# A change to a kernel

A Trainium2 kernel in Tile. Each change is traced through the code before it is run; then its result is given, and at the end why.

## The inputs

From the reference program:

~~~python
D_MODEL = 1024
BATCH = 1
SEQ = 4096
DEPTH = 1
DEC_BATCH = 8
DEC_SEQ = 8
PAST_LEN = 4096
PAGE_SIZE = 128
HEAD_DIM = 64
ATTN_HEADS = D_MODEL // 128
KV_HEADS = max(1, ATTN_HEADS // 4)
Q_PER_KV = ATTN_HEADS // KV_HEADS
ATTN_DIM = ATTN_HEADS * HEAD_DIM
KV_DIM = KV_HEADS * HEAD_DIM
WINDOW = 128
ATTN_BLOCK = WINDOW
MEM_HEADS = 4
MEM_DIM = MEM_HEADS * HEAD_DIM
N_MEM = 256
CONV_DIM = D_MODEL - ATTN_DIM - MEM_DIM
CONV_W = 3
CONV_BUF = CONV_W - 1
MIX_DIM = CONV_DIM + ATTN_DIM + MEM_DIM
IN_DIM = 4 * CONV_DIM + 2 * ATTN_DIM + 2 * KV_DIM + 2 * MEM_DIM
RMS_EPS = 1e-6
kernel_name = "hymba_conv_swa_sink_memxattn_step"
_drawn_inputs = setup_inputs
def setup_inputs(seed: int = 0) -> dict:
    key = jax.random.key(seed)
    ks = jax.random.split(key, 20)
    f32 = jnp.float32
    nrm = lambda k, shp, sc: jax.random.normal(k, shp, f32) * sc
    return {
        "x_prompt": nrm(ks[0], (BATCH, SEQ, D_MODEL), 1.0),
        "x_sample": nrm(ks[1], (DEC_BATCH, DEC_SEQ, D_MODEL), 1.0),
        "mem_prompt": nrm(ks[2], (BATCH, N_MEM, D_MODEL), 1.0),
        "cache_win_k": nrm(ks[3], (DEPTH, DEC_BATCH, WINDOW, KV_HEADS, HEAD_DIM), 1.0),
        "cache_win_v": nrm(ks[4], (DEPTH, DEC_BATCH, WINDOW, KV_HEADS, HEAD_DIM), 1.0),
        "state_conv": nrm(ks[5], (DEPTH, DEC_BATCH, CONV_BUF, CONV_DIM), 1.0),
        "cache_mem_k": nrm(ks[6], (DEPTH, DEC_BATCH, N_MEM, MEM_HEADS, HEAD_DIM), 1.0),
        "cache_mem_v": nrm(ks[7], (DEPTH, DEC_BATCH, N_MEM, MEM_HEADS, HEAD_DIM), 1.0),
        "norm_pre": 1.0 + nrm(ks[8], (DEPTH, D_MODEL), 0.05),
        "norm_post": 1.0 + nrm(ks[9], (DEPTH, D_MODEL), 0.05),
        "norm_mem": 1.0 + nrm(ks[10], (DEPTH, D_MODEL), 0.05),
        "w_in": nrm(ks[11], (DEPTH, D_MODEL, IN_DIM), D_MODEL ** -0.5),
        "conv_w": nrm(ks[12], (DEPTH, CONV_W, CONV_DIM), CONV_W ** -0.5),
        "attn_sinks": nrm(ks[13], (DEPTH, ATTN_HEADS), 0.5),
        "w_mem_kv": nrm(ks[14], (DEPTH, D_MODEL, 2 * MEM_DIM), D_MODEL ** -0.5),
        "w_out": nrm(ks[15], (DEPTH, MIX_DIM, D_MODEL), MIX_DIM ** -0.5),
    }
def setup_inputs(seed=0):
    import zlib
    import numpy as np
    out = dict(_drawn_inputs(seed))
    spreads = {}
    factors = {'attn_sinks': 8.0}
    for name, (base, spread) in spreads.items():
        noise = np.random.default_rng([zlib.crc32(name.encode()), seed]).standard_normal(out[name].shape)
        drawn = base * np.exp(spread * noise) if base else spread * noise
        out[name] = jnp.asarray(drawn.astype(out[name].dtype))
    for name, factor in factors.items():
        out[name] = (out[name] * factor).astype(out[name].dtype)
    return out
~~~

## The kernel

This version passes the check below. Parts that the changes do not touch are left out, as marked.

~~~python
from contextlib import ExitStack
import concourse.bass as bass
import concourse.tile as tile
from concourse import mybir
from concourse.masks import make_identity
from concourse._compat import with_exitstack
F32 = mybir.dt.float32
F32R = mybir.dt.float32r
U8 = mybir.dt.uint8
AF = mybir.ActivationFunctionType
ALU = mybir.AluOpType
AX = mybir.AxisListType
P = 128
D = 1024
KT = D // P
KH = KT // 2
HD = 64
NS = 64
NB = 8
NT = 4096 + NS
HW = 416
BW = 2 * HW
NBLK = NT // BW
RG = 104
RJ = BW // RG
CT = 256
# ... lines 27 to 29 left out
NEG = -3.0e38
PRODUCTS = (("A11", "B11"), ("S2", "T2"), ("A12", "B21"), ("S3", "T3"), ("S1", "T1"), ("A22", "T4"), ("S4", "B22"))
NP_ = len(PRODUCTS)
# ... lines 33 to 39 stand in the diff
def hybrid_layer(ctx: ExitStack, tc: tile.TileContext, a: dict):
    nc = tc.nc
    TE, V, S, G, DMA = nc.tensor, nc.vector, nc.scalar, nc.gpsimd, nc.sync
    const = ctx.enter_context(tc.tile_pool(name="const", bufs=1))
# ... lines 44 to 67 stand in the diff
    tp = [pool(own, f"t{n}") for n in range(3)]
    rp = [pool(own, f"r{n}") for n in range(4)]
    early = ExitStack()
    wp.append(pool(early, "w5"))
# ... lines 72 to 74 left out
    def ring(pools):
        order = list(pools)
        def next_():
            order.append(order.pop(0))
            return order[-1]
        next_.order = order
# ... lines 81 to 95 stand in the diff
        return x_of().tile([P, KH, HW], F32, tag="x", name=name)
    def store(dst, src):
        G.dma_start(dst, src)
# ... lines 99 to 109 left out
    def load_raw(key, o, queue=DMA):
        b, g, q, _ = key
# ... lines 112 to 117 left out
    def fill(key):
        split_w(key, raws.pop(key))
    def fill_sum(key):
        b, g, q, o = key
        w = split_w(key, raws[key] if o == "S2" else raws.pop(key))
        t = wd[GROUPS[g][q], o] = tc.dram_tile([P, 2, 512], F32, name=f"wd{g}_{q}{o}")
        store(t, f(w))
    def sums(b, g, q):
        r = {o: raws.pop((b, g, q, o)) for o in ("A11", "A21", "A22")}
        G.tensor_tensor(r["A22"], r["A21"], r["A22"], op=ALU.add)
        G.tensor_tensor(r["A21"], r["A11"], r["A21"], op=ALU.subtract)
        V.tensor_tensor(r["A11"], r["A22"], r["A11"], op=ALU.subtract)
        raws[b, g, q, "S1"], raws[b, g, q, "S3"], raws[b, g, q, "S2"] = r["A22"], r["A21"], r["A11"]
    def last_sum(b, g, q):
        t = raws.pop((b, g, q, "A12"))
        V.tensor_tensor(t, t, raws.pop((b, g, q, "S2")), op=ALU.subtract)
# ... lines 134 to 148 stand in the diff
        return gpre[:, kk : kk + 1]
    def x_scale(b, o):
        x, half = xs[b, o], int(o[2]) - 1
        for k in range(KH):
            V.scalar_tensor_tensor(x[:, k], x[:, k], gain_of(o, k), rows[b][:, half * HW : (half + 1) * HW], op0=ALU.mult, op1=ALU.mult)
    def x_gain(b, o):
# ... lines 155 to 157 left out
    def x_sum(b, o):
        x, y, to = {"T1": ("B12", "B11", None), "T3": ("B22", "B12", "B12"), "T2": ("B22", "T1", "B11"), "T4": ("B21", "T2", "B21")}[o]
        t = raw_x(f"x{b}{o}") if to is None else xs[b, to]
        V.tensor_tensor(t, xs[b, x], xs[b, y], op=ALU.subtract)
        xs[b, o] = t
    SLOT = {h: i for i, (_, h) in enumerate(PRODUCTS)}
    operand = {}
# ... lines 165 to 172 stand in the diff
        for k in range(KH):
# ... lines 174 to 181 stand in the diff
        if g < 0:
            queue.dma_start(t[:NS], a["x_s"])
            queue.dma_start(t[NS:RG], a["x_p"][: RG - NS, :])
# ... lines 185 to 192 left out
    def row_factors(b):
        r = factors.pop(b)
        G.tensor_scalar(r[:RG, 0:RJ], r[:RG, 0:RJ], 1.0 / D, EPS, op0=ALU.mult, op1=ALU.add)
        G.tensor_tensor(r[:RG, 0:RJ], r[:RG, 0:RJ], mhalf[:RG, 0:RJ], op=ALU.pow)
        G.dma_start(rowd[b].rearrange("(i p) -> p i", p=RG), r[:RG, 0:RJ])
    def row_spread(b, queue=DMA):
        rows[b] = rbp.tile([P, BW], F32, tag="rb", name=f"rb{b}")
        queue.dma_start(rows[b], rowd[b].partition_broadcast(P))
    def z_rows(b, z):
        z = z.rearrange("p a b n -> p a (b n)")
        w = z.shape[1]
        V.tensor_tensor(z, z, rows[b].unsqueeze(1).to_broadcast([P, w, BW]), op=ALU.mult)
    def flat(z):
# ... lines 206 to 241 stand in the diff
            us_of.append(tiny.tile([P, NB, 10], F32, tag="us", name=f"us{ct}", bufs=2))
            DMA.dma_start(us_of[ct][:, :, 0:2], a["convst"][ct])
    def finish_conv(b, ct, z1, z2):
        zc, zg, zh, zb = flat(z1[:, 0]), flat(z1[:, 1]), flat(z2[:, 0]), flat(z2[:, 1])
# ... lines 246 to 259 stand in the diff
                V.tensor_copy(ub[:, 0:2], ub_prev[ct])
            V.tensor_tensor(ub[:, 2:], zc[:, ns:], zh[:, ns:], op=ALU.mult)
            ub_prev[ct] = tiny.tile([P, 2], F32, tag=f"tail{ct}", name=f"tail{b}_{ct}", bufs=2)
# ... lines 263 to 310 stand in the diff
                if (b, g) == (0, 0):
                    continue
                s0 = at[b, g, 0]
                qs = range(len(GROUPS[g]))
                if b == 0 or (b, g) == (1, 0):
# ... lines 316 to 330 stand in the diff
                        keys = [(b, g, q, o) for q in qs]
                        if o[0] == "S":
# ... lines 333 to 354 stand in the diff
            for t, o in ((s(5, 2), "B11"), (s(5, 4), "T2"), (s(5, 4), "B21"), (s(5, 6), "T3"),
                         (at[b, 0, 0], "T1"), (at[b, 0, 1], "T4"), (at[b, 0, 2], "B22")):
                job_at(t, lambda b=b, o=o: x_split(b, o))
# ... lines 358 to 370 stand in the diff
        sink, nsink = (keep.tile([P, 8], F32, name=n) for n in ("sink", "nsink"))
        third["sink"], third["nsink"] = sink, nsink
        wmask = third["wmask"] = keep.tile([P, 2, P], U8, name="wmask")
# ... lines 374 to 377 left out
        third["pre"] = right.enter_context(tc.tile_pool(name="pre", bufs=1, side="right"))
        third["parts"] = third["pre"].tile([P, 12, CT], F32, tag="q", name="mparts").rearrange("p (a b) n -> p a b n", a=6)
        third["parts"] = third["parts"].rearrange("p a b n -> p a (b n)")
        third["mrows"] = third["pre"].tile([P, 4, P + CT], F32, tag="k", name="mrows").rearrange("p a n -> p (a n)")
        third["mem"] = mem_stack.enter_context(tc.tile_pool(name="mem", bufs=3, side="right"))
# ... lines 383 to 391 left out
        third[k] = xm, wm
# ... lines 393 to 398 left out
        S.activation(t, t, AF.Square, accum_out=mss[:, i : i + 1])
# ... lines 400 to 405 left out
            third["acc"] = [third["ps"].tile([P, 512], F32, tag="m", name=f"mem_acc{m}") for m in range(2)]
        xm, wm = third.pop(k)
        xs, wl = (third["parts"][:, 2 * (k % 3) + i].bitcast(F32R) for i in range(2))
        xs = xs.rearrange("p (a n) -> p a n", a=2)
# ... lines 410 to 414 left out
        V.tensor_tensor(wl, wm, f(wh), op=ALU.subtract)
# ... lines 416 to 419 left out
        k, xs, wh, wl = third.pop("sum")
# ... lines 421 to 427 left out
            V.tensor_scalar(o, third["acc"][m], mss[:, 2 * m : 2 * m + 1], None, op0=ALU.mult)
# ... lines 429 to 432 left out
        t = third["ps"].tile([P, 512], F32, tag="m", name="mkt").rearrange("p (j m k) -> p j m k", j=2, m=2)
# ... lines 434 to 443 left out
    def first_chunk():
        mem_stack.close()
        third["place"] = pool(right, "place", side="right").tile([P, KT, CT], F32, name="mix0")
        third["work"] = mem_stack.enter_context(tc.tile_pool(name="work", bufs=4, side="right"))
        chunk_load(0)
        chunk = chunks[0]
# ... lines 450 to 453 left out
    def plan_third():
        n0 = at[NBLK - 1, 0, 3]
        third_at = lambda n, fn: pieces_at.setdefault(n0 + n, []).append(fn)
# ... lines 457 to 464 left out
        for i in range(4):
            load_at(n0 + 2 * i, lambda i=i: mem_rows(i))
            job_at(n0 + 2 * i + 2, lambda i=i: mem_row_sums(i))
# ... lines 468 to 481 stand in the diff
    def x1_slot(s):
# ... lines 483 to 489 stand in the diff
        w, raw = x1_slot(j), wo_raw.pop(j)
        wo[k][h] = w
        S.copy(w[:, 0], raw)
        V.tensor_tensor(w[:, 1], raw, f(w[:, 0]), op=ALU.subtract)
    def product(w, h, bank, first, last, more):
# ... lines 495 to 501 stand in the diff
    def evict(p, acc, z1, z2):
        c = acc[:, : z2.shape[1], :HW]
        h = lambda z, half: z[:, :, half]
        add = lambda dst, other: V.tensor_tensor(dst, c, other, op=ALU.add)
# ... lines 506 to 546 left out
    def spare(*names):
        for n in names:
            if n[0] == "z":
                yield zp[int(n[1])].tile([P, 2, 2, HW], F32, tag="z", name="nat").rearrange("p a b n -> p (a b n)")
            else:
                yield xp[int(n[1])].tile([P, KH, HW], F32, tag="x", name="nat").rearrange("p k n -> p (k n)")
    pieces_at, ends_at, zs_of = {}, {}, {}
    chunks = {}
# ... lines 555 to 579 stand in the diff
    def step(i):
        b, g, p = steps[i]
        plain = (b, g) == (0, 0)
# ... lines 583 to 589 stand in the diff
        else:
            (wo_, xo), c, begin, end = PRODUCTS[p], "AYAYZYZ"[p], p in (0, 1, 4), True
        if begin:
            zs_of.setdefault("acc", {})[c] = accumulator(f"c{b}_{g}_{p}")
        acc = zs_of["acc"][c]
# ... lines 595 to 601 left out
        for fn in jobs[half:]:
# ... lines 603 to 607 left out
        if plain and end:
            S.copy(zs_of[b, g][p % 2 == 0][:, :, (p - 4) // 2], acc[:, :, :HW])
        elif not plain:
            evict(p, acc, *zs_of[b, g])
# ... lines 612 to 618 stand in the diff
        for o in ("A11", "A22"):
            for q in range(2):
                load_raw((0, 0, q, o), o)
            if o == "A11":
                x_load(0, "B12")
        plan_ends()
        plan_start()
# ... lines 626 to 647 stand in the diff
        psa.close()
        ps = {tag: ctx.enter_context(tc.tile_pool(name=f"ps{tag}", bufs=1 if tag == "pv" else 2, space=bass.MemoryType.PSUM))
              for tag in ("s", "t", "z", "pv")}
        vp = ctx.enter_context(tc.tile_pool(name="vp", bufs=5, side="right"))
        yp = ctx.enter_context(tc.tile_pool(name="yp", bufs=2, side="right"))
        bq = att.enter_context(tc.tile_pool(name="bq", bufs=1))
        places = {tag: att.enter_context(tc.tile_pool(name=tag, bufs=1 if tag == "yn" else 2))
                  for tag in ("sm", "p", "yn", "pt", "pv")}
        keys = att.enter_context(tc.tile_pool(name="keys", bufs=1))
        places["xpt"] = att.enter_context(tc.tile_pool(name="xpt", bufs=2))
        bp = {"k": keys, "vT": att.enter_context(tc.tile_pool(name="vT", bufs=1)), "q": bq}
        mixp = att.enter_context(tc.tile_pool(name="mixp", bufs=1))
        late = att.enter_context(tc.tile_pool(name="late", bufs=1))
        third["gpost"] = late.tile([P, D], F32, name="gpost")
        third["spare"] = late.tile([P, 2, 512], F32R, name="parts")
# ... lines 663 to 671 stand in the diff
            return third["ps"].tile([P, 512], F32, tag="m", name=name)
        if tag == "pv":
            return ps[tag].tile([P, 2, 512], F32, tag=tag, name=name)[:, 0]
        return ps[tag].tile([P, 512], F32, tag=tag, name=name)
    def work(shape, tag, name):
        if ps is None:
            return third["work"].tile(shape, F32, tag="u", name=name)
        return places[tag].tile(shape, F32, tag=tag, name=name)
    class Pipe:
        def __init__(self):
            self.waiting, self.due, self.t = [], {}, 0
        def add(self, pair):
            left, right, both = pair
            self.waiting += [(left, None), (right, both)]
        def start(self):
            values, transposes, factors = self.due.pop(self.t, ([], [], []))
            at = lambda n: self.due.setdefault(self.t + n, ([], [], []))
            if self.waiting:
                unit, both = self.waiting.pop(0)
# ... lines 691 to 700 left out
        def drain(self):
            while self.waiting or self.due:
# ... lines 703 to 710 left out
    class Chunk:
# ... lines 712 to 715 left out
        def pool(self, tag):
            return third["pre"] if self.c == 0 or self.c % 2 else bp[tag]
# ... lines 718 to 762 left out
        def cross_pair(self, j, band_values):
            c, pts = self.c, [[], []]
            def both():
# ... lines 766 to 771 left out
                gate = self.mix[:, 2 + j, :]
                V.tensor_tensor(gate, gate, o, op=ALU.mult)
            return *(self.cross_unit(2 * j + hh, pts[hh]) for hh in range(2)), both
        def cross_unit(self, h, pts):
# ... lines 776 to 782 stand in the diff
                    TE.matmul(s[:, i, :], q[:, i * P : i * P + P], third["mk"][:, part, h, :], start=part == 0, stop=part == 1)
            V.tensor_reduce(mx[:, :nb], s, axis=AX.X, op=ALU.max)
            V.tensor_scalar(nm[:, :nb], mx[:, :nb], -SCALE, None, op0=ALU.mult)
# ... lines 786 to 825 left out
        def window_unit(self, i, kvh, steps):
# ... lines 827 to 829 left out
            for half in range(2):
                s = psum("s", f"ws{b}_{kvh}_{half}")
                s3 = s.rearrange("p (h k) -> p h k", h=2)
                for hh in range(2):
                    for part in range(2):
                        TE.matmul(s3[:, hh, :], self.q[:, 4 + 2 * (2 * half + hh) + kvh, i * P : i * P + P],
# ... lines 836 to 854 stand in the diff
            yield 1
            t = psum("t", f"wt{b}_{kvh}")
# ... lines 857 to 869 left out
    def chunk_load(c):
        if c < NCH:
            chunks[c] = Chunk(c)
            chunks[c].load_queries() if c == 2 else chunks[c].load_keys()
            chunks[c].load_keys() if c == 2 else chunks[c].load_queries()
    def transpose_to(dst, srcs, name):
        t = psum("t", name)
        off = 0
        for s_, r in srcs:
# ... lines 879 to 884 stand in the diff
        km, (p, on, pt) = big[:, 0:8].rearrange("p (a b) n -> p a b n", a=2), (big[:, i] for i in (8, 9, 10))
        qb = big[:, 11].rearrange("p (j b c) -> p j b c", j=2, b=nb)
        vm = (mixp, yp)[bh].tile([P, KT, CT], F32, tag="mix", name=f"svm{bh}", bufs=1).rearrange("p (a b) n -> p a b n", a=2)
# ... lines 888 to 898 left out
        s = psum("s", f"sms{bh}")[:, :256]
        for b in range(nb):
# ... lines 901 to 907 stand in the diff
        V.reciprocal(rd[:, 0:1], den[:, 0:1])
        V.tensor_scalar(p, p, rd[:, 0:1], None, op0=ALU.mult)
# ... lines 910 to 933 left out
    def sample_window():
        keys = bp["k"].tile([P, 4, P + CT], F32, tag="k", name="skc").rearrange("p a n -> p (a n)")
# ... lines 936 to 957 left out
        sm = [sms[i // 2][:, i % 2] for i in range(4)]
# ... lines 959 to 968 left out
        for half, s3 in enumerate(both):
            for i in range(2):
                pr = 2 * half + i
# ... lines 972 to 990 stand in the diff
        yield
        pt = work([P, 512], "pt", "swpt")
        transpose_to(pt, [(sm[i][:, 0:P], P) for i in range(4)], "swt0")
# ... lines 994 to 999 left out
        TE.matmul(o, vn, ptn, start=True, stop=False)
# ... lines 1001 to 1013 left out
    class Block:
# ... lines 1015 to 1020 left out
        def split(self):
# ... lines 1022 to 1032 left out
            V.tensor_tensor(lo, src, f(hi), op=ALU.subtract)
            self.hl = [hi, lo]
        def run(self, last, start, split, starts):
# ... lines 1036 to 1042 stand in the diff
                    split()
                acc = psum("z", f"y{b}_{p}")[:, : c1 - c0]
                j, passes = 0, 3 if m == P else 2
                for k in range(KT):
                    if k in starts:
                        start()
                    for l, r in ((0, 0), (1, 0), (0, 1)) if m == P else ((0, 0), (0, 1)):
                        TE.matmul(acc, self.hl[l][:, k], wo[k][c0 // 512][:, r, c0 % 512 : c0 % 512 + c1 - c0], start=j == 0, stop=j == passes * KT - 1)
                        j += 1
                if m < P:
                    S.copy(yn[:m, c0:c1], acc[m : 2 * m])
                    V.tensor_tensor(acc[:m], acc[:m], yn[:m, c0:c1], op=ALU.add)
                end = last and p == 2
                if not end:
                    V.tensor_tensor(yn[:m, c0:c1], acc[:m], gpost[:m, c0:c1], op=ALU.mult)
                S.activation((psum("t", "sq") if end else acc)[:m, : c1 - c0], acc[:m], AF.Square, scale=float(D) ** -0.5, accum_out=st[:m, p : p + 1])
                if last and p == 1:
                    V.tensor_tensor(st[:m, 0:1], st[:m, 0:1], st[:m, 1:2], op=ALU.add)
            p = len(parts) - 1
            V.tensor_scalar(st[:m, 3:4], st[:m, 0:1], st[:m, p : p + 1], EPS, op0=ALU.add, op1=ALU.add)
            G.tensor_tensor(st[:m, 3:4], st[:m, 3:4], mhalf[:m, 0:1], op=ALU.pow)
            if last:
                V.tensor_tensor(yn[:m, 768:D], acc[:m], gpost[:m, 768:D], op=ALU.mult)
            for cs in (slice(0, 512), slice(512, D)) if last else (slice(0, D),):
                V.scalar_tensor_tensor(self.xr[:m, cs], yn[:m, cs], st[:m, 3:4], self.xr[:m, cs], op0=ALU.mult, op1=ALU.add)
                DMA.dma_start(dst[:, cs], self.xr[:m, cs])
# ... lines 1069 to 1090 left out
    def run(i, start, starts=(2, 6)):
        def split():
            if i + 1 < len(blocks) and blocks[i + 1].b != 32:
                blocks[i + 1].split()
        if i != 1:
            split()
        if i + 2 < len(blocks):
            blocks[i + 2].load()
        if blocks[i].b == 32:
            blocks[i].split()
        blocks[i].run(i == len(blocks) - 1, start, split if i == 1 else lambda: None, starts)
    stages = [sample_mem(0), sample_mem(1), sample_window()]
    sample_at = {}
    for i, quarters in enumerate(((1, 3, 5, 7, 9), (8, 11, 13, 15, 16), (0, 8, 10, 12))):
        for n in quarters:
            sample_at.setdefault(n, []).append(stages[i])
# ... lines 1107 to 1112 stand in the diff
    for i in range(31):
        run(i, late_start if i >= 26 else start, (0, 2, 4, 6) if i < 2 else (2, 6))
    for stage in stages:
        for _ in stage:
# ... lines 1117 to 1135 left out
    cols = []
    cat = np.arange
    for ct in range(2):
# ... lines 1139 to 1212 left out
~~~

## The check

Each version is built for the chip and then run in the instruction-level simulator with its race detector on. The run must end, and the outputs must be finite and agree with the reference within bounds. A version can fail by a data race, a semaphore race, a deadlock, NaN or inf, wrong values, a read of memory that it has not written, or a refusal by the build. The simulator fills memory that was never written with NaN and refuses most reads of bytes that still belong to an earlier tile. Tile gives a tile its slot at its first write; tiles of one tag take their slots in the order in which the code first writes them, while other ready work may be reordered; a deadlock over slots is found when the kernel is built.

## Change 1, to the kernel above

~~~diff
--- before.py
+++ after.py
@@ -33,7 +33,9 @@
 PLAIN = (("A21", "B11"), ("A11", "B11"), ("A21", "B12"), ("A11", "B12"), ("A22", "B21"), ("A12", "B21"), ("A22", "B22"), ("A12", "B22"))
 GROUPS = (((14, 15), (16, 17)), ((0, 1), (2, 3)), ((4, 5), (6, 7)), ((18, 19), (20, 21)), ((12, 13),), ((8, 9), (10, 11)))
 NG = len(GROUPS)
-XS = 2 * KH * HW
+XR = 448
+XS = KH * XR
+UNSCALED = 2
 def f(ap):
     return ap.bitcast(F32)
 @with_exitstack
@@ -44,24 +46,20 @@
     tiny = ctx.enter_context(tc.tile_pool(name="tiny", bufs=3))
     gpre = const.tile([P, KT], F32, name="gpre")
     S.dma_start(gpre, a["gpre"])
-    ident = const.tile([P, P], F32, name="ident")
-    make_identity(nc, ident)
     mhalf = const.tile([P, 8], F32, name="mhalf")
     G.memset(mhalf, -0.5)
     gmem = const.tile([P, KT], F32, name="gmem")
     convw = const.tile([P, 2, 3], F32, name="convw")
     mss = const.tile([P, 4], F32, name="mss")
-    zs = const.tile([P, 14, NS], F32, name="zs")
-    mix_s = const.tile([P, 8, NS], F32, name="mix_s")
     rowd = [tc.dram_tile([BW], F32, name=f"rowd{b}") for b in range(NBLK)]
     qd = tc.dram_tile([2, 7, P, NT], F32R, name="qd")
     vd = tc.dram_tile([P, NT], F32, name="vd")
     md = tc.dram_tile([KT, P, NT], F32, name="md")
     gd = tc.dram_tile([D], F32, name="gd")
     pool = lambda where, name, bufs=1, **k: where.enter_context(tc.tile_pool(name=name, bufs=bufs, **k))
-    x1 = pool(ctx, "x1").tile([P, 6 * XS], F32R, name="x1")
+    x1 = pool(ctx, "x1").tile([P, 11 * XS], F32R, name="x1")
     x2 = ExitStack()
-    x6 = pool(x2, "x2").tile([P, XS], F32R, name="x2")
+    x6 = pool(x2, "x2").tile([P, 3 * XS], F32R, name="x2")
     own = ExitStack()
     zp = [pool(own, f"z{n}") for n in range(3)]
     wp = [pool(own, f"w{n}") for n in range(5)]
@@ -81,15 +79,17 @@
         return next_
     z_of, w_of, t_of, r_of, x_of = (ring(pools) for pools in (zp, wp, tp, rp, xp))
     def slot(i):
-        return (x6[:, :] if i == 6 else x1[:, i * XS : (i + 1) * XS]).rearrange("p (a k n) -> p a k n", a=2, k=KH)
+        places = [x1[:, n * XS : (n + 1) * XS] for n in range(11)] + [x6[:, n * XS : (n + 1) * XS] for n in range(3)]
+        return [t.rearrange("p (k n) -> p k n", k=KH)[:, :, :HW] for t in places[2 * i : 2 * i + 2]]
     psa = ExitStack()
     banks = {"c": pool(psa, "c", 4, space=bass.MemoryType.PSUM)}
     def accumulator(name):
         return banks["c"].tile([P, 2, 512], F32, tag="c", name=name)
     def z_tile(name):
         return z_of().tile([P, 2, 2, HW], F32, tag="z", name=name)
-    def temp(name):
-        return t_of().tile([P, 2 + BW], F32, tag="t", name=name)
+    def temp(name, ub=False):
+        where = tp[2] if ub else t_of()
+        return where.tile([P, BW + (64 if where is tp[2] else 0)], F32, tag="t", name=name)
     def raw_w(name):
         return r_of().tile([P, 512], F32, tag="r", name=name)
     def raw_x(name):
@@ -134,15 +134,16 @@
         raws[b, g, q, "S4"] = t
     rows, nat, factors = {}, {}, {}
     xs = {}
-    def x_load(b, o, parts=KH):
+    def x_load(b, o, k0=0, k1=KH):
         kh, g0 = int(o[1]) - 1, (2 * b + int(o[2]) - 1) * HW
-        t = xs[b, o] = raw_x(f"x{b}{o}")
+        if k0 == 0:
+            xs[b, o] = raw_x(f"x{b}{o}")
+        t = xs[b, o]
         g = g0
         while g < g0 + HW:
             src, off, n = (a["xt0"], g, 320) if g < 320 else (a["xt"][(g - 320) // 384], (g - 320) % 384, 384)
             w = min(n - off, g0 + HW - g)
-            for k in range(0, KH, parts):
-                DMA.dma_start(t[:, k : k + parts, g - g0 : g - g0 + w], src[:, KH * kh + k : KH * kh + k + parts, off : off + w])
+            DMA.dma_start(t[:, k0:k1, g - g0 : g - g0 + w], src[:, KH * kh + k0 : KH * kh + k1, off : off + w])
             g += w
     def gain_of(o, k):
         kk = KH * (int(o[1]) - 1) + k
@@ -165,8 +166,8 @@
     def x_split(b, o, at=None):
         x, s = xs[b, o], slot(SLOT[o] if at is None else at)
         operand[o] = s
-        S.copy(s[:, 0], x)
-        V.tensor_tensor(s[:, 1], x, f(s[:, 0]), op=ALU.subtract)
+        S.copy(s[0], x)
+        V.tensor_tensor(s[1], x, f(s[0]), op=ALU.subtract)
     def x_split_gain(b, o, meanwhile):
         x, s = xs[b, o], slot(SLOT[o])
         operand[o] = s
@@ -174,8 +175,8 @@
             if k == 1:
                 meanwhile()
             g = gain_of(o, k)
-            S.mul(s[:, 0, k], x[:, k], g)
-            V.scalar_tensor_tensor(s[:, 1, k], x[:, k], g, f(s[:, 0, k]), op0=ALU.mult, op1=ALU.subtract)
+            S.mul(s[0][:, k], x[:, k], g)
+            V.scalar_tensor_tensor(s[1][:, k], x[:, k], g, f(s[0][:, k]), op0=ALU.mult, op1=ALU.subtract)
     def row_load(j, t=None, queue=DMA):
         t = nat[j] = (raw_x(f"nat{j}").rearrange("p k n -> p (k n)") if t is None else t)[:, :D]
         g = RG * j - NS
@@ -206,36 +207,43 @@
         return z.rearrange("p a n -> p (a n)")
     def tokens(b):
         return slice(BW * b, BW * (b + 1))
-    def finish_parts(b, z, idx, zsi):
+    def finish_parts(b, z, idx):
         z = flat(z)
-        if b == 0:
-            S.copy(zs[:, zsi, :], z[:, :NS])
-        if idx == 0 and b == NBLK - 1:
-            kl = temp("kl")
-            S.copy(kl[:, :P], z[:, BW - P :])
-            store(a["o_kp"], kl[:, :P])
-        hi = temp(f"zh{b}_{idx}")[:, :BW].bitcast(F32R)
-        S.copy(hi, z)
-        lo = z.bitcast(F32R)
-        V.tensor_tensor(lo, z, f(hi), op=ALU.subtract)
-        store(f(qd[0, idx, :, tokens(b)]), f(hi))
-        store(f(qd[1, idx, :, tokens(b)]), f(lo))
+        made = []
+        def round_():
+            if idx == 0 and b == NBLK - 1:
+                kl = temp("kl")
+                S.copy(kl[:, :P], z[:, BW - P :])
+                store(a["o_kp"], kl[:, :P])
+            hi = temp(f"zh{b}_{idx}")[:, :BW].bitcast(F32R)
+            made.append(hi)
+            S.copy(hi, z)
+            store(f(qd[0, idx, :, tokens(b)]), f(hi))
+        def rest():
+            lo = z.bitcast(F32R)
+            V.tensor_tensor(lo, z, f(made[0]), op=ALU.subtract)
+            store(f(qd[1, idx, :, tokens(b)]), f(lo))
+        return round_, rest
     def finish_v(b, z):
-        t = temp(f"v{b}")[:, :BW]
-        S.copy(t, flat(z))
-        if b == 0:
-            S.copy(zs[:, 5, :], t[:, :NS])
-        if b == NBLK - 1:
-            store(a["o_vp"], t[:, BW - P :])
-        store(vd[:, tokens(b)], t)
-    def finish_gate(b, z, idx, zsi):
+        def copy():
+            t = temp(f"v{b}")[:, :BW]
+            S.copy(t, flat(z))
+            if b == NBLK - 1:
+                store(a["o_vp"], t[:, BW - P :])
+            store(vd[:, tokens(b)], t)
+        return copy, lambda: None
+    def finish_gate(b, z, idx):
         z = flat(z)
-        th = temp(f"th{b}_{idx}")[:, :BW]
-        S.activation(th, z, AF.Tanh, scale=0.5)
-        V.scalar_tensor_tensor(th, th, 1.0, z, op0=ALU.add, op1=ALU.mult)
-        if b == 0:
-            V.tensor_copy(zs[:, zsi, :], th[:, :NS])
-        store(md[idx, :, tokens(b)], th)
+        made = []
+        def tanh():
+            th = temp(f"th{b}_{idx}")[:, :BW]
+            made.append(th)
+            S.activation(th, z, AF.Tanh, scale=0.5)
+        def gate():
+            th = made[0]
+            V.scalar_tensor_tensor(th, th, 1.0, z, op0=ALU.add, op1=ALU.mult)
+            store(md[idx, :, tokens(b)], th)
+        return tanh, gate
     ub_prev, us_of = [None, None], []
     def us_load():
         for ct in range(2):
@@ -246,14 +254,15 @@
         n, ns = BW, NS if b == 0 else 0
         m = n - ns
         own_ = {}
-        def gate():
-            th = temp(f"cth{b}_{ct}")[:, :BW]
+        def tanh():
+            th = own_["th"] = temp(f"cth{b}_{ct}")[:, :BW]
             S.activation(th, zg, AF.Tanh, scale=0.5)
-            ub = own_["ub"] = temp(f"ub{b}_{ct}")[:, : 2 + m]
+        def product():
+            ub = own_["ub"] = temp(f"ub{b}_{ct}", True)[:, : 2 + m]
             if ns:
                 us = us_of[ct]
                 V.memset(ub[:, 0:2], 0.0)
-                G.tensor_tensor(us[:, :, 2:10], zc[:, :ns].rearrange("p (b t) -> p b t", b=NB),
+                V.tensor_tensor(us[:, :, 2:10], zc[:, :ns].rearrange("p (b t) -> p b t", b=NB),
                                 zh[:, :ns].rearrange("p (b t) -> p b t", b=NB), op=ALU.mult)
                 store(a["o_convs"][ct], us[:, :, 8:10])
             else:
@@ -263,48 +272,44 @@
             V.tensor_copy(ub_prev[ct], ub[:, m : m + 2])
             if b == NBLK - 1:
                 store(a["o_convp"][ct], ub_prev[ct])
-            V.scalar_tensor_tensor(zg, th, 1.0, zg, op0=ALU.add, op1=ALU.mult)
+            V.scalar_tensor_tensor(zg, own_["th"], 1.0, zg, op0=ALU.add, op1=ALU.mult)
             V.scalar_tensor_tensor(zg, zb, 0.5, zg, op0=ALU.mult, op1=ALU.mult)
+            S.mul(zc[:, ns:], ub[:, 0:m], convw[:, ct, 0:1])
         def taps():
             ub, acc = own_["ub"], zc
             if ns:
                 us = us_of[ct]
-                dst, t = (x[:, :ns].rearrange("p (b t) -> p b t", b=NB) for x in (acc, zh))
+                dst, t = (x[:, :ns].rearrange("p (b t) -> p b t", b=NB) for x in (acc, own_["th"]))
                 G.tensor_scalar(dst, us[:, :, 0:8], convw[:, ct, 0:1], None, op0=ALU.mult)
                 for i in (1, 2):
                     G.tensor_scalar(t, us[:, :, i : i + 8], convw[:, ct, i : i + 1], None, op0=ALU.mult)
                     G.tensor_tensor(dst, dst, t, op=ALU.add)
-            S.mul(acc[:, ns:], ub[:, 0:m], convw[:, ct, 0:1])
             for i in (1, 2):
                 V.scalar_tensor_tensor(acc[:, ns:], ub[:, i : i + m], convw[:, ct, i : i + 1], acc[:, ns:], op0=ALU.mult, op1=ALU.add)
-        def end():
-            acc = zc
-            V.tensor_tensor(acc[:, ns:], acc[:, ns:], zg[:, ns:], op=ALU.mult)
-            if ns:
-                G.tensor_tensor(mix_s[:, ct, :], acc[:, :ns], zg[:, :ns], op=ALU.mult)
-            store(md[ct, :, BW * b + ns : BW * b + n], acc[:, ns:])
-        return [gate, taps, end]
+            V.tensor_tensor(acc, acc, zg, op=ALU.mult)
+            store(md[ct, :, tokens(b)], acc)
+        return tanh, product, taps
     def finish(b, g, second, z):
         jobs = []
         for qi, pair in enumerate(GROUPS[g]):
             ct, zq = pair[second], z[:, qi]
             if ct == 13:
-                jobs.append(lambda zq=zq: finish_v(b, zq))
+                jobs.append(finish_v(b, zq))
             elif ct in (8, 9, 14, 15, 16, 17):
-                idx, zsi = (ct - 6, ct + 4) if ct < 12 else (ct - 10, ct - 8)
-                jobs.append(lambda zq=zq, idx=idx, zsi=zsi: finish_gate(b, zq, idx, zsi))
+                jobs.append(finish_gate(b, zq, ct - 6 if ct < 12 else ct - 10))
             else:
-                idx, zsi = (0, 4) if ct == 12 else (ct - 9, ct) if ct < 12 else (ct - 15, ct - 18)
-                jobs.append(lambda zq=zq, idx=idx, zsi=zsi: finish_parts(b, zq, idx, zsi))
-        return jobs
+                jobs.append(finish_parts(b, zq, 0 if ct == 12 else ct - 9 if ct < 12 else ct - 15))
+        return [[jobs_[k] for jobs_ in jobs] for k in range(2)]
     steps = [(0, 0, p) for p in range(len(PLAIN))]
     steps += [(b, g, p) for b in range(NBLK) for g in range(NG) for p in range(NP_) if (b, g) != (0, 0)]
     at = {s: i for i, s in enumerate(steps)}
-    loads, jobs_at = {}, {}
+    loads, jobs_at, fills_at = {}, {}, {}
     def load_at(t, fn):
         loads.setdefault(t, []).append(fn)
     def job_at(t, *fns):
         jobs_at.setdefault(t, []).extend(fns)
+    def fill_at(t, *fns):
+        fills_at.setdefault(t, []).extend(fns)
     def plan_weights():
         for b in range(NBLK):
             for g in range(NG):
@@ -316,15 +321,14 @@
                     for t, o in ((s0 - 5, "A11"), (s0 - 4, "A21"), (s0 - 3, "A22"), (s0 - 2, "A12")):
                         load_at(t, lambda o=o, b=b, g=g, qs=qs: [load_raw((b, g, q, o), o) for q in qs])
                     key = lambda o, b=b, g=g, qs=qs: [(b, g, q, o) for q in qs]
-                    job_at(s0 - 2, *(lambda k=k: split_keep(k) for k in key("A11")))
-                    job_at(s0 - 1, *(lambda b=b, g=g, q=q: sums(b, g, q) for q in qs))
-                    job_at(s0 - 1, *(lambda k=k: fill_sum(k) for k in key("S2")))
-                    job_at(s0, *(lambda k=k: split_keep(k) for k in key("A12")), *(lambda b=b, g=g, q=q: last_sum(b, g, q) for q in qs))
+                    fill_at(s0 - 2, *(lambda k=k: split_keep(k) for k in key("A11")), *(lambda b=b, g=g, q=q: sums(b, g, q) for q in qs))
+                    fill_at(s0 - 1, *(lambda k=k: fill_sum(k) for k in key("S2")))
+                    fill_at(s0, *(lambda k=k: split_keep(k) for k in key("A12")), *(lambda b=b, g=g, q=q: last_sum(b, g, q) for q in qs))
                     load_at(s0 + 1, lambda b=b, g=g, qs=qs: [load_raw((b, g, q, "A22"), "A22") for q in qs])
-                    job_at(s0 + 1, *(lambda k=k: fill_sum(k) for k in key("S3")))
-                    job_at(s0 + 2, *(lambda k=k: fill_sum(k) for k in key("S1")))
-                    job_at(s0 + 3, *(lambda k=k: fill(k) for k in key("A22")))
-                    job_at(s0 + 4, *(lambda k=k: fill_sum(k) for k in key("S4")))
+                    fill_at(s0 + 1, *(lambda k=k: fill_sum(k) for k in key("S3")))
+                    fill_at(s0 + 2, *(lambda k=k: fill_sum(k) for k in key("S1")))
+                    fill_at(s0 + 3, *(lambda k=k: fill(k) for k in key("A22")))
+                    fill_at(s0 + 4, *(lambda k=k: fill_sum(k) for k in key("S4")))
                 else:
                     for p, (o, _) in enumerate(PRODUCTS):
                         u = s0 + p
@@ -333,22 +337,24 @@
                             load_at(u - 2, lambda keys=keys: [load_split(k) for k in keys])
                         else:
                             load_at(u - 4, lambda keys=keys, o=o: [load_raw(k, o) for k in keys])
-                            job_at(u - 2, *(lambda k=k: fill(k) for k in keys))
+                            fill_at(u - 2, *(lambda k=k: fill(k) for k in keys))
     def split_keep(key):
         split_w(key, raws[key])
     def plan_tokens():
         for b in range(1, NBLK):
             s = lambda g, p: at[b - 1, g, p]
             for i in range(RJ):
-                t = s(2, 0) + i
+                t = s(2, 0) - (3 if b > 1 else 0) + i
                 load_at(t, lambda i=i, b=b: row_load(RJ * b + i))
                 job_at(t + 1, lambda i=i, b=b: row_square(RJ * b + i))
-            job_at(s(3, 2), lambda b=b: row_factors(b))
-            load_at(s(3, 4), lambda b=b: row_spread(b))
+            factors_at, spread_at = (s(2, 6), s(3, 2)) if b >= UNSCALED else (s(3, 2), at[b, 0, 4])
+            job_at(factors_at, lambda b=b: row_factors(b))
+            load_at(spread_at, lambda b=b: row_spread(b))
             for i, o in enumerate(("B11", "B12", "B22", "B21")):
-                load_at(s(3, 1 + i), lambda b=b, o=o: x_load(b, o))
-            for t, o in ((s(3, 6), "B11"), (s(4, 1), "B12"), (s(4, 3), "B22"), (s(4, 5), "B21")):
-                job_at(t, lambda b=b, o=o: x_scale(b, o))
+                for k in range(2):
+                    load_at(s(2, 6) + 2 * i + k + (2 if b == 1 else 0), lambda b=b, o=o, k=k: x_load(b, o, 2 * k, 2 * k + 2))
+            for t, o in ((s(3, 4), "B11"), (s(3, 6), "B12"), (s(4, 2), "B22"), (s(4, 5), "B21")):
+                job_at(t, lambda b=b, o=o: (x_scale if b >= UNSCALED else x_gain)(b, o))
             sums_ = {(5, 0): "T1", (5, 1): "T3", (5, 3): "T2", (5, 5): "T4"}
             for (g, p), o in sums_.items():
                 job_at(s(g, p), lambda b=b, o=o: x_sum(b, o))
@@ -358,13 +364,18 @@
     right = ctx.enter_context(ExitStack())
     mem_stack = ExitStack()
     third = {}
+    ident = tiny2 = None
     def third_banks():
         psa.close()
         banks["c"] = pool(psa, "c3", 3, space=bass.MemoryType.PSUM)
         third["ps"] = pool(psa, "psm", 2, space=bass.MemoryType.PSUM)
     def third_start():
+        nonlocal ident, tiny2
         early.close()
+        tiny2 = right.enter_context(tc.tile_pool(name="tiny2", bufs=3, side="right"))
         keep = right.enter_context(tc.tile_pool(name="memkv", bufs=1, side="right"))
+        ident = keep.tile([P, P], F32, name="ident")
+        make_identity(nc, ident)
         third["mk"] = keep.tile([P, 2, 4, 256], F32R, name="mk")
         third["mkv"] = keep.tile([P, 2, 512], F32, name="mkv")
         third["vt"] = keep.tile([P, P], F32, name="vt")
@@ -468,14 +479,16 @@
         job_at(n0 + 9, mem_rms)
         job_at(n0 + 10, mem_out)
         third_at(11, mem_keys)
-        load_at(n0 + 12, first_chunk)
+        load_at(n0 + 11, first_chunk)
         for n in range(21):
-            third_at(13 + n, lambda: third["chunk"].pop(0)())
-        load_at(n0 + 34, lambda: chunk_load(1))
+            third_at(14 + n * 4 // 5, lambda: third["chunk"].pop(0)())
+        load_at(n0 + 31, lambda: chunk_load(1))
         end = at[NBLK - 1, NG - 1, 0]
-        for p, js in enumerate(((), (0, 1), (2, 3), (4, 5), (6, 7, 8), (9, 10, 11, 12), (13,), (14, 15))):
+        for p, js in ((-1, (0, 1)), (0, (2, 3)), (3, (4, 5, 6, 7)), (4, (8, 9, 10, 11)), (6, (12, 13, 14, 15))):
             for j in js:
-                load_at(end + p - 2, lambda j=j: wo_load(j))
+                load_at(end + p, lambda j=j: wo_load(j))
+        for p, js in enumerate(((), (0, 1), (2, 3), (), (4, 5), (6, 7, 8), (9, 10, 11), (12, 13, 14, 15))):
+            for j in js:
                 job_at(end + p, lambda j=j: wo_split(j))
         job_at(end + 6, lambda: blocks[0].split())
     wo, wo_raw = [[None, None] for _ in range(KT)], {}
@@ -483,7 +496,7 @@
         return x1[:, 1024 * s : 1024 * (s + 1)].rearrange("p (a n) -> p a n", a=2)
     def wo_load(j):
         h, k = divmod(j, KT)
-        wo_raw[j] = raw_w(f"wor{j}") if j < 4 else third["work"].tile([P, 512], F32, tag="u", name=f"wor{j}")
+        wo_raw[j] = raw_w(f"wor{j}") if j < 4 or 8 <= j < 12 else third["work"].tile([P, 512], F32, tag="u", name=f"wor{j}")
         DMA.dma_start(wo_raw[j], a["w_out"][k][:, 512 * h : 512 * h + 512])
     def wo_split(j):
         h, k = divmod(j, KT)
@@ -495,7 +508,7 @@
         i = 0
         for k in range(KH):
             ks = slice(k * P, (k + 1) * P)
-            for l, r in ((w[:, 0, ks], h[:, 0, k]), (w[:, 0, ks], h[:, 1, k]), (w[:, 1, ks], h[:, 0, k])):
+            for l, r in ((w[:, 0, ks], h[0][:, k]), (w[:, 0, ks], h[1][:, k]), (w[:, 1, ks], h[0][:, k])):
                 TE.matmul(bank[:, :HW], l, r, start=first and i == 0, stop=last and i == 3 * KH - 1,
                           skip_group_check=more)
                 i += 1
@@ -555,25 +568,30 @@
     def plan_ends():
         for b in range(NBLK):
             for g in range(NG):
-                n = at[0, 1, 0] if (b, g) == (0, 0) else at[b, g, NP_ - 1] + 1
+                n = at[0, 1, 0] if (b, g) == (0, 0) else at[b, g, NP_ - 1]
                 z = lambda which, b=b, g=g: zs_of[b, g][which]
-                scale = lambda which: [lambda b=b, z=z: z_rows(b, z(which))] if b == 0 else []
-                done = lambda which, b=b, g=g, z=z: [lambda: [fn() for fn in finish(b, g, which, z(which))]]
+                scale = lambda which: [lambda b=b, z=z: z_rows(b, z(which))] if b < UNSCALED else []
                 if g in (1, 2):
                     conv = {}
                     def make(b=b, g=g, z=z, conv=conv):
                         conv["jobs"] = finish_conv(b, g - 1, z(0), z(1))
                     run = lambda k, conv=conv: lambda: conv["jobs"][k]()
-                    if b == 0:
-                        front_at(n - 1, *scale(1))
-                    front_at(n, *scale(0), make, run(0))
-                    front_at(n + 1, run(1), run(2))
-                elif (b, g) == (0, 0):
-                    front_at(n, *scale(1), *done(1))
-                    front_at(n + 1, *scale(0), *done(0))
+                    front_at(n, *scale(1))
+                    front_at(n + 1, *scale(0), make)
+                    back_at(n + 1, run(0))
+                    front_at(n + 2, run(1))
+                    front_at(n + 3, run(2))
                 else:
-                    front_at(n - 1, *scale(1), *done(1))
-                    front_at(n, *scale(0), *done(0))
+                    for k, which in enumerate((1, 0)):
+                        made = []
+                        make = lambda made=made, b=b, g=g, which=which, z=z: made.extend(finish(b, g, which, z(which)))
+                        run = lambda j, made=made: lambda: [fn() for fn in made[j]]
+                        front_at(n + k, *scale(which), make)
+                        back_at(n + k, run(0))
+                        front_at(n + k + 1, run(1))
+    back = {}
+    def back_at(t, *fns):
+        back.setdefault(t, []).extend(fns)
     first = {}
     def front_at(t, *fns):
         first.setdefault(t, []).extend(fns)
@@ -583,7 +601,7 @@
         for fn in loads.pop(i, ()):
             fn()
         qs = range(len(GROUPS[g]))
-        jobs = [*first.pop(i, ()), *jobs_at.pop(i, ())]
+        jobs = [*fills_at.pop(i, ()), *first.pop(i, ()), *back.pop(i, ()), *jobs_at.pop(i, ())]
         half = (len(jobs) + 1) // 2
         if plain:
             (wo_, xo), c, begin, end = PLAIN[p], p % 4, p < 4, p >= 4
@@ -612,7 +630,8 @@
         for fn in ends_at.pop(i, ()):
             fn()
     def input_projection():
-        x_load(0, "B11", 2)
+        x_load(0, "B11", 0, 2)
+        x_load(0, "B11", 2, 4)
         for q in range(2):
             load_raw((0, 0, q, "A21"), "A21", S)
         S.mul(tiny.tile([P, 8], F32, tag="mx", name="table"), mhalf, 1.0)
@@ -626,22 +645,25 @@
         plan_weights()
         plan_tokens()
         plan_third()
-        idle = accumulator("idle")
+        idle, ones = accumulator("idle"), wp[4].tile([P, 2, 512], F32, tag="w", name="ones")[:, 0, :P]
+        G.memset(ones, 1.0)
         for _ in range(9):
-            TE.matmul(idle[:, 0, :P], ident, ident, start=True, stop=True)
+            TE.matmul(idle[:, 0, :P], ones, ones, start=True, stop=True)
         x_split_gain(0, "B11", lambda: fill((0, 0, 0, "A21")))
         fill((0, 0, 1, "A21"))
         for i in range(len(steps)):
             step(i)
         n = len(steps)
-        for fn in (*loads.pop(n, ()), *first.pop(n, ()), *jobs_at.pop(n, ())):
-            fn()
-        assert not (loads or first or jobs_at or pieces_at or ends_at), (loads.keys(), first.keys(), jobs_at.keys(), pieces_at.keys(), ends_at.keys())
+        for i in (n, n + 1):
+            for plan in (loads, fills_at, first, back, jobs_at):
+                for fn in plan.pop(i, ()):
+                    fn()
+        assert not any((loads, fills_at, first, back, jobs_at, pieces_at, ends_at))
     in_order = ExitStack()
     in_order.enter_context(tc.manual_schedule(engines={mybir.EngineType.PE, mybir.EngineType.DVE, mybir.EngineType.SP,
                                                        mybir.EngineType.Activation, mybir.EngineType.Pool}))
     def open_attention():
-        nonlocal ps, mixp, places, vp, bp, bq, yp
+        nonlocal ps, mixp, places, vp, bp, bq, yp, zs, mix_s
         own.close()
         x2.close()
         mem_stack.close()
@@ -663,9 +685,10 @@
         DMA.dma_start(third["gpost"], a["gpost"].partition_broadcast(P))
         third["neg"] = late.tile([P, 4, 192], F32, name="sneg")
         third["scol"] = late.tile([P, 2], F32, name="scol")
+        zs, mix_s = late.tile([P, 14, NS], F32, name="zs"), late.tile([P, 8, NS], F32, name="mix_s")
         DMA.dma_start(third["neg"], a["smask"])
         DMA.dma_start(third["scol"][:, 0:1], a["sinkcol"])
-    ps = mixp = places = vp = bp = bq = yp = None
+    ps = mixp = places = vp = bp = bq = yp = zs = mix_s = None
     att = ctx.enter_context(ExitStack())
     def psum(tag, name):
         if ps is None:
@@ -776,7 +799,7 @@
             c, nb = self.c, CT // P
             q = self.q[:, h]
             p = work([P, nb, 256], "p", f"xp{c}_{h}")
-            mx, nm, den, rd = (tiny.tile([P, 4], F32, tag=n, name=f"x{n}{c}_{h}") for n in ("mx", "nm", "den", "rd"))
+            mx, nm, den, rd = (tiny2.tile([P, 4], F32, tag=n, name=f"x{n}{c}_{h}") for n in ("mx", "nm", "den", "rd"))
             s = psum("s", f"xs{c}_{h}").rearrange("p (b k) -> p b k", b=nb)
             for i in range(nb):
                 for part in range(2):
@@ -836,19 +859,19 @@
                                   self.kst[:, 2 * kvh + part, i * P : i * P + 2 * P], start=part == 0, stop=part == 1)
                 S.copy(sm[:, 2 * half : 2 * half + 2, :], s3[:, :, P : 2 * P])
                 V.copy_predicated(sm[:, 2 * half : 2 * half + 2, :], third["wmask"], third["negs"] if first else s3[:, :, 0:P])
-            mx = tiny.tile([P, 4], F32, tag="mx", name=f"wmx{b}_{kvh}")
+            mx = tiny2.tile([P, 4], F32, tag="mx", name=f"wmx{b}_{kvh}")
             V.tensor_reduce(mx, sm, axis=AX.X, op=ALU.max)
-            nm = tiny.tile([P, 4], F32, tag="nm", name=f"wnm{b}_{kvh}")
+            nm = tiny2.tile([P, 4], F32, tag="nm", name=f"wnm{b}_{kvh}")
             V.scalar_tensor_tensor(nm, mx, -SCALE, third["nsink"][:, 4 * kvh : 4 * kvh + 4], op0=ALU.mult, op1=ALU.min)
-            es = tiny.tile([P, 4], F32, tag="es", name=f"wes{b}_{kvh}")
+            es = tiny2.tile([P, 4], F32, tag="es", name=f"wes{b}_{kvh}")
             V.tensor_tensor(es, nm, third["sink"][:, 4 * kvh : 4 * kvh + 4], op=ALU.add)
             S.activation(es, es, AF.Exp)
-            den = tiny.tile([P, 4], F32, tag="den", name=f"wden{b}_{kvh}")
+            den = tiny2.tile([P, 4], F32, tag="den", name=f"wden{b}_{kvh}")
             for hh in range(4):
                 S.activation(sm[:, hh, :], sm[:, hh, :], AF.Exp, bias=nm[:, hh : hh + 1], scale=SCALE,
                              accum_out=den[:, hh : hh + 1])
             V.tensor_tensor(den, den, es, op=ALU.add)
-            rd = tiny.tile([P, 4], F32, tag="rd", name=f"wrd{b}_{kvh}")
+            rd = tiny2.tile([P, 4], F32, tag="rd", name=f"wrd{b}_{kvh}")
             V.reciprocal(rd, den)
             V.tensor_tensor(sm, sm, rd.unsqueeze(2).to_broadcast([P, 4, P]), op=ALU.mult)
             yield 1
@@ -879,6 +902,18 @@
             TE.transpose(t[:r, off : off + P], s_, ident)
             off += P
         S.copy(dst, t[: srcs[0][1], :off])
+    def sample_tokens():
+        lo = work([P, 4, P], "sm", "zs_lo").rearrange("p a n -> p (a n)")[:, : 7 * NS].rearrange("p (a n) -> p a n", n=NS)
+        cols = lambda x: x[:, :, :NS].rearrange("j p n -> p j n")
+        for part, (q, k, m) in enumerate(((zs[:, 0:4], zs[:, 4:5], zs[:, 10:12]), (lo[:, 0:4], lo[:, 4:5], lo[:, 5:7]))):
+            for dst, j0, j1 in ((q, 3, 7), (k, 0, 1), (m, 1, 3)):
+                DMA.dma_start(dst, cols(f(qd[part, j0:j1])))
+        DMA.dma_start(zs[:, 5], vd[:, :NS])
+        DMA.dma_start(zs[:, 6:10], cols(md[4:8]))
+        DMA.dma_start(zs[:, 12:14], cols(md[2:4]))
+        DMA.dma_start(mix_s[:, 0:2], cols(md[0:2]))
+        V.tensor_tensor(zs[:, 0:5], zs[:, 0:5], lo[:, 0:5], op=ALU.add)
+        V.tensor_tensor(zs[:, 10:12], zs[:, 10:12], lo[:, 5:7], op=ALU.add)
     def sample_mem(bh):
         nb = NB // 2
         big = (bq, third["pre"])[bh].tile([P, 12, CT], F32, tag="q", name=f"sq{bh}")
@@ -901,7 +936,7 @@
             for j in range(2):
                 TE.matmul(s[32 * b : 32 * b + 32, :], qb[:, j, b, :], km[:, j, b, :], start=j == 0, stop=j == 1,
                           tile_position=(0, 32 * b))
-        mx, nm, den, rd = (tiny.tile([P, 4], F32, tag=n, name=f"sm{n}{bh}") for n in ("mx", "nm", "den", "rd"))
+        mx, nm, den, rd = (tiny2.tile([P, 4], F32, tag=n, name=f"sm{n}{bh}") for n in ("mx", "nm", "den", "rd"))
         V.tensor_reduce(mx[:, 0:1], s, axis=AX.X, op=ALU.max)
         V.tensor_scalar(nm[:, 0:1], mx[:, 0:1], -SCALE, None, op0=ALU.mult)
         S.activation(p, s, AF.Exp, bias=nm[:, 0:1], scale=SCALE, accum_out=den[:, 0:1])
@@ -972,19 +1007,19 @@
                 tc.keep_in_program_order(TE.matmul(s3[:, i, P:192], qb[:, 2 * pr : 2 * pr + 2, :].rearrange("p b c -> p (b c)"),
                                                    zs[:, 4, :], start=True, stop=True))
             S.copy(sms[half], s3[:, :, 0:192])
-        mx = tiny.tile([P, 4], F32, tag="mx", name="swmx")
+        mx = tiny2.tile([P, 4], F32, tag="mx", name="swmx")
         for half in range(2):
             V.copy_predicated(sms[half], msk[:, 2 * half : 2 * half + 2], neg[:, 2 * half : 2 * half + 2])
             V.tensor_reduce(mx[:, 2 * half : 2 * half + 2], sms[half], axis=AX.X, op=ALU.max)
-        nm = tiny.tile([P, 4], F32, tag="nm", name="swnm")
+        nm = tiny2.tile([P, 4], F32, tag="nm", name="swnm")
         V.tensor_scalar(nm, mx, -SCALE, scol[:, 1:2], op0=ALU.mult, op1=ALU.min)
-        es = tiny.tile([P, 4], F32, tag="es", name="swes")
+        es = tiny2.tile([P, 4], F32, tag="es", name="swes")
         S.activation(es, nm, AF.Exp, bias=scol[:, 0:1])
-        den = tiny.tile([P, 4], F32, tag="den", name="swden")
+        den = tiny2.tile([P, 4], F32, tag="den", name="swden")
         for i in range(4):
             S.activation(sm[i], sm[i], AF.Exp, bias=nm[:, i : i + 1], scale=SCALE, accum_out=den[:, i : i + 1])
         V.tensor_tensor(den, den, es, op=ALU.add)
-        rd = tiny.tile([P, 4], F32, tag="rd", name="swrd")
+        rd = tiny2.tile([P, 4], F32, tag="rd", name="swrd")
         V.reciprocal(rd, den)
         for i in range(4):
             V.tensor_scalar(sm[i], sm[i], rd[:, i : i + 1], None, op0=ALU.mult)
@@ -1036,7 +1071,7 @@
             b, m = self.b, self.m
             yn = work([P, D], "yn", f"yn{b}")
             dst = a["o_ys"] if b == 32 else a["o_yp"][b * P : (b + 1) * P, :]
-            st = tiny.tile([P, 4], F32, tag="ms", name=f"yst{b}")
+            st = tiny2.tile([P, 4], F32, tag="ms", name=f"yst{b}")
             parts = [(0, 512), (512, 768), (768, D)] if last else [(0, 512), (512, D)]
             for p, (c0, c1) in enumerate(parts):
                 if p == 1:
@@ -1107,6 +1142,8 @@
     quarter = [0]
     def late_start():
         start()
+        if quarter[0] == 0:
+            sample_tokens()
         for stage in sample_at.get(quarter[0], ()):
             next(stage, None)
         quarter[0] += 1
~~~

### Trace

1. The diff, in order.
   - `XS` becomes one half-operand, 4*448 = 1792 columns. `x1` becomes 11*XS, `x2` becomes 3*XS, and `slot` returns a list of two views.
   - `ident`, `zs` and `mix_s` move to later pools.
   - `temp` gets a `ub` flag. Tiles are [P, 832], or [P, 896] in `tp[2]`.
   - `x_load` takes a k range, and operand indexing changes in the splits and in `product`.
   - The finish jobs become two halves, and conv becomes `tanh, product, taps`.
   - Weight fills move to `fills_at`, row and x timings move, and `UNSCALED` blocks 0 and 1 use row scaling of z.
   - The memory and output-weight plan is retimed, and `plan_ends` is spread over more steps with `back`.
   - The warm-up matmuls use `ones`. `tiny2` replaces `tiny` in attention.
   - `sample_tokens` reloads the sample rows from DRAM.

2. Slots. `places` has 14 entries. Slot 0 is x1 columns 0..3583, slot 4 is 14336..17919, slot 5 is x1 17920..19711 plus the first part of x2, and slot 6 is x2 parts 1 and 2. Nothing overlaps. `x1_slot(15)` ends at 16384, under 19712. Columns 416..447 of each k are never read through `[:, :, :HW]`.

3. Does `wo_split` overwrite an operand still needed? Trip p=1 writes 0..2047 (slot 0, product 0 done). p=4 writes 4096..6143 (slot 1). p=5 writes 6144..9215 (slots 1 and 2). p=6 writes 9216..12287 (slots 2 and 3). p=7 writes 12288..16383 (slots 3 and 4), after the last step. Each slot's product precedes it in the trace, and Tile tracks the WAR.

4. `ub` width: for b >= 1 it is 2+832 = 834, inside 896. For b = 0 it is 2+768 = 770. The new conv code also takes `t` from `own_["th"]` rather than `zh`, so `th` lives into `taps` when b = 0.

5. Which pool holds `th` when `ub` is made? `ring` does `order.append(order.pop(0))` and returns `order[-1]`, so ring call k gives `tp[k % 3]`. `temp(..., True)` picks `tp[2]` directly and does not advance the ring. Pools come from `pool(own, f"t{n}")` with the default `bufs=1`, and every tile has tag "t". Hence `tp[2]` has exactly one slot, shared by ring tiles and `ub`.

6. Counting ring calls by hand in block 0, from the printed users of `temp`:
   - Group 0 is (14,15),(16,17), all gates. which=1 makes two, k=0,1; which=0 makes two, k=2,3.
   - Group 1 is conv ct=0: `tanh` is k=4, so `tp[1]`, and `ub` is in `tp[2]`. k=2 was also in `tp[2]`, but its `gate` ran and its store was issued steps earlier. That closes.
   - Group 2 is conv ct=1: `tanh` is k=5, so `tp[2]`. Its `ub` is also `tp[2]`.

7. Following group 2 of block 0. n = at[0,2,6]. `back_at(n + 1, run(0))` writes `th` with `S.activation(th, zg, AF.Tanh, scale=0.5)`, taking the single slot of `tp[2]`. `front_at(n + 2, run(1))` runs `product`: `ub = own_["ub"] = temp(f"ub{b}_{ct}", True)` and then `V.memset(ub[:, 0:2], 0.0)`, the first write of `ub`. That write needs the slot of `th`. Yet later in the same job stands `V.scalar_tensor_tensor(zg, own_["th"], 1.0, zg, ...)`, and in `taps`, with b = 0, G writes and reads `own_["th"]` as `t`. So `th` cannot be released before `ub` is written, unless the later work is scheduled first.

8. Could the scheduler lift the read of `th` over the memset? `in_order.enter_context(tc.manual_schedule(engines={PE, DVE, SP, Activation, Pool}))` is entered in the function body ahead of `open_attention`; the line that calls `input_projection` is left out. If the projection is traced under it, DVE keeps program order: memset first, waiting on a release that depends on a later DVE instruction. That is a cycle over a slot. Without that order, the `th` readers do not use `ub`, so a reorder could be possible.

9. Could left-out code shift the ring so that this never happens? Per block the calls are 4 (g0) + 1 + 1 (conv) + 4 (g3) + 2 (g4) + 4 (g5) = 16, where the earlier code had 18 with `ub` in the ring. Since 16 mod 3 is 1, block b starts at residue b, and the conv tiles `th` have residues b+1 and b+2. Over five blocks these take every residue: b=0 gives 1,2; b=1 gives 2,0; b=2 gives 0,1; b=3 gives 1,2; b=4 gives 2,0. A constant number of extra calls at the start at most shifts the hit to another block or conv tile. Extra calls in every block could dodge it. A row-square scratch of D = 1024 columns does not fit a `temp` of 832 or 896, so that unseen job is an unlikely user. The rest stays unseen.

10. In block 1 the same clash arises with ct=0 (k=20, residue 2): `V.tensor_copy(ub[:, 0:2], ub_prev[ct])` waits for `th`, whose reader follows on DVE. The fault is not special to b = 0.

11. Conv's z tiles now last until step at[g+1,2] (`zc`, `zg`), while `zh` and `zb` end at at[g+1,1]. Whether the new group's z tile takes a freed pool depends on left-out lines of `evict` and the z allocation, so nothing is concluded from it.

12. Sample data. qd index 0 is the key (zs 4), 1..2 the memory queries (10, 11), 3..6 the window queries (0..3). md 4..7 feed zs 6..9, and md 2..3 feed zs 12..13. The sums hi+lo restore z. md 0..1 for b = 0 now include the sample columns, since `store(md[ct, :, tokens(b)], acc)` covers all 832. The mapping matches the removed copies.

13. Warm-up and identity. `ones` is written by `G.memset` before the matmuls read it. `ident` is built in `third_start`, reached through the nonlocal, before attention uses it. `zs` and `mix_s` are nonlocal in `open_attention`, and `late_start` calls `sample_tokens` before the stages. `ones` sits in `wp[4]` and is last read by the idle matmuls, ahead of ring tiles, so it can be released.

14. Weighing. The remapped operands and reloaded sample rows hold in the printed lines. The cycle of steps 6 to 10 is met earliest: with one slot in `tp[2]`, `th` for the second conv tile of block 0 and its `ub` need it at once, with DVE in program order. The forecast is a slot deadlock found at the build. The remaining doubt is unseen `temp` calls and the place where the manual order begins.

Verdict before the run: it deadlocks (chance of passing: 24 in 100).

### Result

The version deadlocked.

~~~text
DeadlockException: Deadlock detected!
Tile ub0_1_1235 (needed by I-1236, InstMemset from kernel.py::264) is waiting for a slot of tag 't' of pool 't2' (bufs=1); all of that tag's slots are held by cth0_1_1188.
Tile wr0_4_0A22_1335 (needed by I-1336, InstDMACopy from kernel.py::113) is waiting for a slot of tag 'r' of pool 'r0' (bufs=1); all of that tag's slots are held by wr0_3_0A22_1026.
If the tiles on a line above must be live at the same time, raise bufs= for their tag or give some of them another tag.
  line 1229, in kernel: with _tile.TileContext(nc) as tc:
~~~

## Trying a fix

Steps 5 to 7 found it: `ub0_1` waits in `t2` (`bufs=1`) for `cth0_1`, read later in `product`. `wr0_4_0A22` waiting on `wr0_3_0A22` looks consequential, since the holder's fill follows the stuck memset on DVE. Conv `th` needs a pool other than `tp[2]` in every block.

~~~diff
--- before.py
+++ after.py
@@ -256,5 +256,5 @@
         own_ = {}
         def tanh():
-            th = own_["th"] = temp(f"cth{b}_{ct}")[:, :BW]
+            th = own_["th"] = tp[ct].tile([P, BW], F32, tag="t", name=f"cth{b}_{ct}")
             S.activation(th, zg, AF.Tanh, scale=0.5)
         def product():
~~~

`ct` is 0 or 1, so the conv `th` never shares `tp[2]` with `ub`, whatever the block's ring position. Ring calls fall to 14 a block; the printed plan finishes earlier temporaries before each conv `tanh` and `ub`, so no new cycle follows. Tile widths stay 832 and 896. The `r0` wait should clear with DVE. The remaining risk is a fault hidden behind this one, in the z slots or the sample reload. Chance of passing: 77 in 100.

The patched version passed the check.

The run confirms that a fixed pool for the conv `th` removes the deadlock, and the `r0` wait goes with it; the patched version was not run on a chip. The body of `split_w`, which the fill calls, is left out, so that the fill stood behind the memset on DVE stays inferred. The patch cures the fault. It gives up rotation for `th`: `cth0_0` now waits on `tp[0]` for the k=3 tile. "Ring calls fall to 14 a block" holds for blocks 0 to 3; in the last block `kl` makes 15.

## Why change 1 failed

The rule comes from the printed pools and is borne out by the build: where a tag has one slot, a second tile's first write must not precede the last use of the first, unless the engines are free to reorder the two.

In the kernel before the change, the conv `th` and `ub` were taken by successive ring calls, so they always lay in different pools. The change took `ub` out of the ring and left `th` in it. That the readers of `th` could not move ahead of the memset is likely a matter of engine order, which the message does not state.

On a chip. The build stops while the instructions are being ordered, so no program exists and nothing reaches a chip.

The trace in hindsight. The forecast was right, and steps 5 to 7 decided it. Step 9 is false for the last block, where `kl` makes 17 calls against 19 before; that call comes after the conv tiles, so the residues stand.

Step 14 takes "DVE in program order" as given, though step 8 left it conditional on an unprinted call; the result fits it but does not print it. Step 9's doubt about unseen `temp` calls is settled for block 0. Its later blocks, and step 10's clash in block 1, were not reached by the failing build.

Step 11 left the z tiles open. The patched version keeps their timing and passed, so they hide no second deadlock, and the reload of step 12 gives outputs within the bounds.

To carry over. When a change pins one tile to a fixed pool of a rotating set with bufs=1, run the rotation by hand and check, for each two tiles that follow each other in that pool, that the last use of the earlier one, read or write, comes before the first write of the later one or is free to go ahead of it.
